# A change to a kernel

A Trainium2 kernel in Tile for eight cores. Each change is traced through the code before it is run; then its result is given, and at the end why.

## The inputs

From the reference program:

~~~python
D_MODEL = 1024
BATCH = 1
SEQ = 512
DEPTH = 1
CHUNK = 64
HEAD_DIM = 64
N_FOX_HEADS = D_MODEL // (2 * HEAD_DIM)
N_SB_HEADS = D_MODEL // (2 * HEAD_DIM)
N_HEADS = N_FOX_HEADS + N_SB_HEADS
D_FOX = N_FOX_HEADS * HEAD_DIM
D_SB = N_SB_HEADS * HEAD_DIM
D_MIX = D_FOX + D_SB
QBLOCK = 128
N_EXPERTS = 16
N_GROUPS = 4
EXPERTS_PER_GROUP = N_EXPERTS // N_GROUPS
TOP_K = 2
D_EXPERT = D_MODEL
EXPERT_BLOCK = 128
DEEPNORM_ALPHA = (2 * DEPTH) ** 0.25
DEEPNORM_BETA = (8 * DEPTH) ** -0.25
LN_EPS = 1e-5
RMS_EPS = 1e-6
N_MOD = 6
SPLIT_POINTS = (D_FOX, 2 * D_FOX, 3 * D_FOX, 4 * D_FOX, 4 * D_FOX + N_FOX_HEADS,
                4 * D_FOX + N_FOX_HEADS + D_SB, 4 * D_FOX + N_FOX_HEADS + 2 * D_SB)
N_IN = 4 * D_FOX + N_FOX_HEADS + 3 * D_SB
kernel_name = "hybrid_fox_stickbreak_grouped_moe_deepnorm"
_drawn_inputs = setup_float32
def setup_float32(seed: int = 0) -> dict:
    key = jax.random.key(0)
    ks = jax.random.split(key, 18)
    f32 = jnp.float32
    nrm = lambda k, shape, s: jax.random.normal(k, shape, f32) * s
    col_scale = jnp.concatenate([jnp.ones((2 * D_FOX,), f32), jnp.full((D_FOX,), DEEPNORM_BETA, f32),
                                 jnp.ones((D_FOX + N_FOX_HEADS + 2 * D_SB,), f32),
                                 jnp.full((D_SB,), DEEPNORM_BETA, f32)])
    return {
        "x": nrm(ks[0], (BATCH, SEQ, D_MODEL), 1.0),
        "c": nrm(ks[1], (BATCH, D_MODEL), 1.0),
        "w_mod": nrm(ks[2], (DEPTH, D_MODEL, N_MOD * D_MODEL), 0.5 * D_MODEL ** -0.5),
        "b_mod": nrm(ks[3], (DEPTH, N_MOD * D_MODEL), 0.02),
        "w_in": nrm(ks[4], (DEPTH, D_MODEL, N_IN), D_MODEL ** -0.5) * col_scale,
        "b_forget": jax.random.uniform(ks[5], (DEPTH, N_FOX_HEADS), f32, 1.0, 5.0),
        "out_norm_g": 1.0 + nrm(ks[6], (DEPTH, D_MIX), 0.02),
        "w_out": nrm(ks[7], (DEPTH, D_MIX, D_MODEL), D_MIX ** -0.5 * DEEPNORM_BETA),
        "ln1_g": 1.0 + nrm(ks[8], (DEPTH, D_MODEL), 0.02),
        "ln1_b": nrm(ks[9], (DEPTH, D_MODEL), 0.02),
        "w_router": nrm(ks[10], (D_MODEL, N_EXPERTS), D_MODEL ** -0.5),
        "b_router": nrm(ks[11], (N_EXPERTS,), 0.01),
        "w_gate": nrm(ks[12], (DEPTH, N_EXPERTS, D_MODEL, D_EXPERT), D_MODEL ** -0.5),
        "w_up": nrm(ks[13], (DEPTH, N_EXPERTS, D_MODEL, D_EXPERT), D_MODEL ** -0.5 * DEEPNORM_BETA),
        "w_down": nrm(ks[14], (DEPTH, N_EXPERTS, D_EXPERT, D_MODEL), D_EXPERT ** -0.5 * DEEPNORM_BETA),
        "ln2_g": 1.0 + nrm(ks[15], (DEPTH, D_MODEL), 0.02),
        "ln2_b": nrm(ks[16], (DEPTH, D_MODEL), 0.02),
    }
def setup_float32(seed=0):
    import zlib
    import numpy as np
    out = dict(_drawn_inputs(seed))
    spreads = {}
    factors = {'out_norm_g': 4.424, 'ln2_g': 2.874, 'ln2_b': 2.858}
    for name, (base, spread) in spreads.items():
        noise = np.random.default_rng([zlib.crc32(name.encode()), seed]).standard_normal(out[name].shape)
        drawn = base * np.exp(spread * noise) if base else spread * noise
        out[name] = __import__('jax').numpy.asarray(drawn.astype(out[name].dtype))
    for name, factor in factors.items():
        out[name] = (out[name] * factor).astype(out[name].dtype)
    return out
def setup_inputs():
    return {k: jnp.asarray(v).astype(jnp.bfloat16) for k, v in setup_float32(0).items()}
~~~

## The kernel

This version passes the check below. Parts that the changes do not touch are left out, as marked.

~~~python
from concourse import mybir
import concourse.bass as bass
from concourse.kernels.custom_comms import mesh
from concourse.dve_ops import TENSOR_MUL_SAT
bf = mybir.dt.bfloat16
f32 = mybir.dt.float32
f16 = mybir.dt.float16
ACT = mybir.ActivationFunctionType
ALU = mybir.AluOpType
AX = mybir.AxisListType
G8 = [list(range(8))]
ALPHA = 2.0 ** 0.25
NEG = -1.0e30
BIG = 3.0e38
i32 = mybir.dt.int32
u32 = mybir.dt.uint32
SYNC = mybir.DependencyInfo(mybir.DependencyClass.Sync, mybir.DependencyReason.DATA)
def input_shard_spec():
    c8 = ("core_a", "core_b", "hbm")
    return {
        "w_gate": (None, None, None, c8),
        "w_up": (None, None, None, c8),
        "w_down": (None, None, c8, None),
    }
def kernel(tc, ins, outs):
    nc = tc.nc
    ds = bass.ds
    pid = nc.partition_id()
    I = {k: ins[k] for k in ins}
    with tc.sbuf_pool(name="sb", bufs=1) as sb:
        early = tc.sbuf_pool(name="early", bufs=1)
        eb = early.__enter__()
        EARLY = {"cT", "wm1", "wm2", "bm1", "bm2", "xs", "wqk", "wv", "bfg", "uT", "qT", "kT", "vv", "gt", "lf", "m1", "m1all", "m2", "m2all", "perm", "pmask",
# ... lines 34 to 37 left out
        def T(shape, dt, name):
            return (eb0 if name in EARLY0 else eb if name in EARLY else sb).tile(shape, dt, name=name)
# ... lines 40 to 70 left out
        def ld(c, out, in_, eng=q):
            late.append(eng.dma_start(out=out, in_=in_))
            cost.append(c)
# ... lines 74 to 112 left out
        gates = [[], [], [], [], []]
        for n in range(len(late)):
# ... lines 115 to 123 left out
            else:
                tc.add_manual_dep(late[n].ins, late[m].ins.name, SYNC, reason="pace")
        first = gates[0]
        def open_gate(lst, ins):
            for d in lst:
                tc.add_manual_dep(d.ins, ins.ins.name, SYNC, reason="pace")
        gp = nc.gpsimd
# ... lines 131 to 143 left out
        def warm(ps_tile, n, after=None):
            for _ in range(n):
                mm = nc.tensor.matmul(ps_tile[:], wz[:, 0:128], wz[:], start=True, stop=True, skip_group_check=True)
                if after is not None:
                    tc.add_manual_dep(mm.ins, after.ins.name, SYNC, reason="keep the PE clock up")
                    after = None
        gp.affine_select(idb[:], onesb[:], pattern=[[1, 128]], compare_op=ALU.is_equal, fill=0.0, base=0, channel_multiplier=-1)
        nc.vector.tensor_copy(idh[:], idb[:])
        gp.affine_select(mfox[:], zb[:], pattern=[[-1, 128]], compare_op=ALU.is_ge, fill=NEG, base=0, channel_multiplier=1)
        gp.affine_select(msb[:], zb[:], pattern=[[1, 128]], compare_op=ALU.is_gt, fill=NEG, base=0, channel_multiplier=-1)
        gp.affine_select(ntri[:], nones[:], pattern=[[-1, 128]], compare_op=ALU.is_ge, fill=0.0, base=0, channel_multiplier=1)
        sc1 = T([128, 8], f32, "sc1")
        cs = T([128, 8], f16, "cs")
# ... lines 157 to 171 left out
        FB = T([128, 512], f32, "FB")
# ... lines 173 to 178 left out
        rs8 = T([128, 8, 1], f32, "rs8")
        tt8 = T([128, 8], f32, "tt8")
        ss8 = T([128, 8], f32, "ss8")
        sq8 = T([128, 8, 64], f32, "sq8")
        nc.vector.memset(smf[:], 1.0)
        gall = sb.tile([128, 4, 32], f32, name="gall")
        x1all = sb.tile([128, 4, 1024], f16, name="x1all")
        xh = sb.tile([128, 4, 512], bf, name="xh")
        cctx = tc.collective(replica_groups=G8, shared_outs=[m1all[:], m2all[:], a2r[:], x1all[:], gall[:], xh[:]], sems=6)
        cc = cctx.__enter__()
        bcast = cc.remote_dma_broadcast_einops
        with tc.psum_pool(name="ps0", bufs=1) as ps, tc.manual_schedule(engines={mybir.EngineType.PE, mybir.EngineType.Activation}):
            def bank(nm, shape, dt=f32, bufs=1):
                return ps.tile(shape, dt, name=nm, bufs=bufs)
            def xpose(k, px, js):
                for j in js:
                    nc.tensor.transpose(px[:, j * 128:(j + 1) * 128], xs[:, j, k * 128:(k + 1) * 128], idb[:])
            pxs = []
            warm(bank("pl", [128, 512], f32, 2), 5)
            for k in range(5):
                nm = ("z0", "z1", "z2", "pv", "pv")[k]
                pxs.append(bank(nm, [128, 512], bf, 2 if nm == "pv" else 1))
                xpose(k, pxs[k], (0, 1))
            warm(bank("pl", [128, 512], f32, 2), 1)
            p1 = bank("of", [128, 2])
            for j in range(2):
# ... lines 205 to 207 left out
            ev = nc.vector.tensor_copy(m1[:], p1[:])
            open_gate(first[1:], ev)
            inc = bcast(m1all[:], m1[:], remote_sem=cc.sems[0], repeat="R p f -> S p R f")
            cc.wait_inc(cc.sems[0], inc, acquire=[m1all[:]])
            sca = T([128, 8], f32, "sca")
            nc.vector.tensor_scalar(sca[:], m1all[:, 4:8, :].rearrange("p r j -> p (r j)"), 1.0, None, ALU.add)
            warm(bank("pl", [128, 512], f32, 2), 3)
            for k in range(5):
                xpose(k, pxs[k], (2, 3))
# ... lines 217 to 245 left out
            for j in range(4):
                L = 512 - j * 128
# ... lines 248 to 253 left out
            def vproj(j):
                pv = bank("pv", [128, 2, 192], f32, 2)
                for i in range(2):
                    for k in range(8):
                        nc.tensor.matmul(pv[:, i, :], uT[:, k, (2 * j + i) * 128:(2 * j + i + 1) * 128], wv[:, k, 0:192], start=(k == 0), stop=(k == 7), skip_group_check=True)
                nc.vector.tensor_copy(vv[:, 2 * j:2 * j + 2, :], pv[:])
            actx = tc.sbuf_pool(name="at", bufs=2)
            at = actx.__enter__()
            def fox_qk(i):
                L = (i + 1) * 128
                pl = bank("pl", [128, 512], f32, 2)
                nc.tensor.matmul(pl[:, i * 128:L], idb[:], mfox[:], start=True, stop=False, skip_group_check=True)
                nc.tensor.matmul(pl[:, 0:L], qT[0:64, i * 128:L], kT[0:64, 0:L], start=False, stop=True, skip_group_check=True)
                nm = at.tile([128, 1], f32, name="nm", bufs=4)
                lg = at.tile([128, 512], f32, name="lg")
                nc.vector.tensor_tensor_reduce(out=lg[:, 0:L], in0=pl[:, 0:L], in1=FB[:, 0:L], scale=-1.0, scalar=BIG, op0=ALU.add, op1=ALU.min, accum_out=nm[:])
                P = at.tile([128, L], f16, name=f"P{i}", bufs=1)
                sl = i
                nc.scalar.activation(P[:, 0:L], lg[:, 0:L], ACT.Exp, bias=nm[:], scale=-1.0, accum_out=smf[:, sl:sl + 1])
                return P
            def fox_t(i, P):
                L = (i + 1) * 128
                pt = bank("pv", [128, 512], f16, 2)
                for j in range(i + 1):
                    nc.tensor.transpose(pt[:, j * 128:(j + 1) * 128], P[:, j * 128:(j + 1) * 128], idh[:])
                PT = at.tile([128, 512], f16, name="PT")
                nc.vector.tensor_copy(PT[:, 0:L], pt[:, 0:L])
                return PT
            def fox_m(i, PT):
                for j in range(i + 1):
                    nc.tensor.matmul(of[:, i, :], PT[:, j * 128:(j + 1) * 128], vv[:, j, 0:64], start=(j == 0), stop=(j == i), skip_group_check=True)
            def sb_acc(j):
                L = 512 - j * 128
                z = pz[j]
                for j2 in range(j, 4):
                    nc.tensor.matmul(z[:, (j2 - j) * 128:L], ntri[:] if j2 == j else nones[:], spT[:, j2, j2 * 128:], start=False, stop=True, skip_group_check=True)
                nc.scalar.activation(wT[:, j, j * 128:], z, ACT.Exp)
# ... lines 291 to 324 left out
            incm = bcast(m2all[:], m2[:], remote_sem=cc.sems[1], repeat="R p f -> S p R f")
            warm(wpl, 6)
            pot = bank("pv", [128, 512], f16, 2)
            a2f = a2a[:].rearrange("p a b -> p (a b)")
            nc.vector.scalar_tensor_tensor(tt8[:], smf[:], 64e-6, smf[:], ALU.mult, ALU.mult)
            nc.scalar.activation(sq8[:, 4:8, :], os_[:], ACT.Square)
            nc.vector.tensor_reduce(ss8[:, 4:8], sq8[:, 4:8, :], AX.X, ALU.add)
            nc.scalar.activation(sq8[:, 0:4, :], of[:], ACT.Square)
            nc.vector.tensor_reduce(ss8[:, 0:4], sq8[:, 0:4, :], AX.X, ALU.add)
            tadd = nc.vector.tensor_tensor(tt8[:], tt8[:], ss8[:], ALU.add)
            nc.scalar.activation(tt8[:], tt8[:], ACT.Ln, scale=1.0 / 64)
            nc.scalar.activation(rs8[:, :, 0], tt8[:], ACT.Exp, scale=-0.5)
            with tc.issue_after(tadd.ins):
                nc.vector.tensor_tensor(gt[:], of[:], gt[:], ALU.mult)
            nc.vector.tensor_tensor(Oa[:, :, 0:64], gt[:], rs8[:, 0:4, :].to_broadcast([128, 4, 64]), ALU.mult)
            for i in range(4):
                nc.scalar.activation(Oa[:, i, 64:128], os_[:, i, :], ACT.Copy, scale=rs8[:, 4 + i, :])
            for i in range(4):
                nc.tensor.transpose(pot[:, i * 128:(i + 1) * 128], Oa[:, i, :], idh[:])
            warm(wpl, 4)
            open_gate(gates[1], nc.vector.tensor_scalar(a2f, pot[:], ongf[:], None, ALU.mult))
            actx.__exit__(None, None, None)
        early0.__exit__(None, None, None)
        inca = bcast(a2r[:], a2a[:], remote_sem=cc.sems[2], rearrange="R p S f -> S p R f")
        cc.wait_inc(cc.sems[1], incm, acquire=[m2all[:]])
        cc.wait_inc(cc.sems[2], inca, acquire=[a2r[:]])
        lb = sb
        gown = eb.tile([64, 32], f32, name="gown")
        nc.vector.memset(gown[:, 21:32], 0.0)
        eps = eb.tile([128, 1], f32, name="eps")
        eps2 = lb.tile([128, 1], f32, name="eps2")
        nc.vector.memset(eps[:], 1e-5)
        nc.vector.memset(eps2[:], 1e-5 / ALPHA ** 2)
        stri = lb.tile([128, 128], f16, name="stri")
        ones1 = lb.tile([128, 128], f16, name="ones1")
        iot = lb.tile([128, 512], f16, name="iot")
        toki = lb.tile([128, 4], i32, name="toki")
        tokr = lb.tile([128, 4], i32, name="tokr")
        tok = lb.tile([128, 4], f16, name="tok")
        esel = lb.tile([4, 4, 128], f16, name="esel")
        ones4 = lb.tile([4, 4, 128], f16, name="ones4")
        bmf = eb.tile([128, 128], f32, name="bmf")
        idf = eb.tile([128, 128], f32, name="idf")
        onek = lb.tile([128, 128], f16, name="onek")
        zer = lb.tile([128, 16], f32, name="zer")
# ... lines 370 to 372 left out
        nc.vector.memset(zer[:], 0.0)
        gp.affine_select(stri[:], ones1[:], pattern=[[-1, 128]], compare_op=ALU.is_ge, fill=0.0, base=0, channel_multiplier=1)
        nc.vector.tensor_scalar(stri[:], stri[:], -1.0, None, ALU.mult)
        gp.iota(iot[:], pattern=[[1, 512]], base=0, channel_multiplier=0, allow_small_or_imprecise_dtypes=True)
        gp.iota(toki[:], pattern=[[16, 4]], base=0, channel_multiplier=1)
        gp.iota(tokr[:], pattern=[[0, 4]], base=0, channel_multiplier=1)
        nc.vector.tensor_scalar(tokr[:], tokr[:], 4, None, ALU.logical_shift_right)
        nc.vector.tensor_scalar(tokr[:], tokr[:], 48, None, ALU.mult)
        nc.vector.tensor_tensor(tok[:], toki[:], tokr[:], ALU.add)
        gp.affine_select(esel[:], ones4[:], pattern=[[1, 4], [0, 128]], compare_op=ALU.is_equal, fill=0.0, base=0, channel_multiplier=-1)
        nc.vector.tensor_copy(idf[:], idb[:])
        nc.vector.tensor_tensor(bmf[:, 0:64], idf[:, 0:64], idf[:, 64:128], ALU.add)
        nc.vector.tensor_scalar(bmf[:, 0:64], bmf[:, 0:64], 1.0 / 1024, None, ALU.mult)
        nc.vector.tensor_copy(bmf[:, 64:128], bmf[:, 0:64])
        xow = lb.tile([128, 4, 64], f16, name="xow")
        osc = lb.tile([64, 2], f32, name="osc")
        eown = eb.tile([128, 1, 16], f32, name="eown")
        nc.vector.tensor_copy(eown[:, 0, :], idf[:, ds(pid * 16, 16)])
        onef = eb.tile([128, 1], f32, name="onef")
        nc.vector.memset(onef[:], 1.0)
        gfc = lb.tile([128, 8], f32, name="gfc")
        shp = lb.tile([128, 8], f32, name="shp")
        scp = lb.tile([128, 8], f32, name="scp")
        one1 = eb.tile([128, 1], f32, name="one1")
        nc.vector.memset(one1[:], 1.0)
        onep = eb.tile([128, 128], f16, name="onep")
        nc.vector.memset(onep[:], 1.0)
        perm = T([128, 8, 128], f16, "perm")
        for k in range(8):
            gp.affine_select(perm[:, k, :].rearrange("p (a b) -> p a b", b=16), onep[:].rearrange("p (a b) -> p a b", b=16), pattern=[[0, 8], [-8, 16]], compare_op=ALU.is_equal, fill=0.0, base=-k, channel_multiplier=1)
        pmask = T([128, 1, 8], f16, "pmask")
        gp.affine_select(pmask[:, 0, :], onep[:, 0:8], pattern=[[-16, 8]], compare_op=ALU.is_ge, fill=0.0, base=0, channel_multiplier=1)
        gp.affine_select(pmask[:, 0, :], pmask[:, 0, :], pattern=[[16, 8]], compare_op=ALU.is_ge, fill=0.0, base=15, channel_multiplier=-1)
        with tc.psum_pool(name="ps3", bufs=1) as ps, tc.sbuf_pool(name="lt", bufs=1) as lt, tc.manual_schedule(engines={mybir.EngineType.PE}):
            x1 = lt.tile([128, 512], f16, name="x1")
            u2own = lt.tile([128, 8, 64], f16, name="u2own")
            gab = lt.tile([128, 512], f32, name="gab")
            mrs = m2all[:].rearrange("p r j -> p (r j)")
            msp = lt.tile([128, 2, 32], f16, name="msp")
            nc.vector.tensor_copy(msp[:, 0, :], mrs)
            nc.vector.tensor_tensor(msp[:, 1, :], mrs, msp[:, 0, :], ALU.subtract)
            pga = ps.tile([128, 512], f32, name="pga")
            for k in range(8):
                h, j = k // 4, k % 4
                for t in range(2):
                    nc.tensor.matmul(pga[h * 64:h * 64 + 64, j * 128:(j + 1) * 128], msp[:, t, k:k + 1].to_broadcast([128, 64]), idh[:], start=(j == 0 and t == 0), stop=(j == 3 and t == 1), skip_group_check=True)
            nc.scalar.activation(gab[:], pga[:], ACT.Identity, bias=one1[:])
            r1 = lt.tile([128, 512], f32, name="r1")
            py = ps.tile([128, 512], f32, name="py")
# ... lines 422 to 425 left out
            ppm = ps.tile([128, 8, 16], f32, name="ppm")
# ... lines 427 to 429 left out
            pms = lt.tile([128, 2, 8, 8], f32, name="pms")
# ... lines 431 to 435 left out
            bsp = lt.tile([128, 8], f32, name="bsp")
# ... lines 437 to 439 left out
            shf = lt.tile([128, 8], f32, name="shf")
            l1f = lb.tile([128, 2, 8, 1], f32, name="l1f")
# ... lines 442 to 448 left out
            wrs = lt.tile([128, 8, 2, 16], f16, name="wrs")
            wrf = lt.tile([128, 8, 16], f32, name="wrf")
            wrb = lt.tile([128, 8, 16], f32, name="wrb")
# ... lines 452 to 456 left out
            lgt = ps.tile([64, 16], f32, name="plg")
            for k in range(8):
                nc.tensor.matmul(lgt[:], shf[:, k:k + 1].to_broadcast([128, 64]), wrb[:, k, :], start=(k == 0), stop=False)
            pm = lt.tile([64, 5], f32, name="pm")
            nc.vector.memset(pm[:, 0:1], 0.0)
            mxt = lt.tile([64, 8], f32, name="mxt")
            nc.vector.memset(mxt[:], 1.0e38)
            mv = lt.tile([128, 2], f32, name="mv")
            mv2 = lt.tile([128, 2], f32, name="mv2")
            rstd = lt.tile([128, 1], f32, name="rstd")
            nmr = lt.tile([128, 1], f32, name="nmr")
            sqj = lt.tile([128, 512], f32, name="sqj")
# ... lines 469 to 471 left out
            pmv = ps.tile([128, 2], f32, name="pmv")
# ... lines 473 to 477 left out
            nc.scalar.activation(rstd[:], rstd[:], ACT.Exp, scale=-0.5)
            open_gate(gates[2], nc.vector.tensor_scalar(x1[:], r1[:], mv2[:, 0:1], rstd[:], ALU.subtract, ALU.mult))
            inc = 0
            for h in range(2):
                for j in range(4):
                    inc += bcast(x1all[:, j, h * 512:(h + 1) * 512], x1[h * 64 + 16 * j:h * 64 + 16 * j + 16, :], remote_sem=cc.sems[3], repeat="R p f -> S (R p) f")
            pxt = ps.tile([128, 2, 4, 64], f16, name="pxt")
            pxv = pxt[:].rearrange("p h k t -> p k h t")
# ... lines 486 to 488 left out
            for k in range(8):
                for t in range(2):
                    nc.tensor.matmul(lgt[:], u2own[:, k, :], wrs[:, k, t, :], start=False, stop=(k == 7 and t == 1))
            sow = lt.tile([128, 2, 4, 16], f32, name="sow")
            for t, v in enumerate((scp, shp)):
                nc.vector.tensor_tensor(sow[:, t], v[:].rearrange("p (k o) -> p k o", o=1)[:, 4:8].to_broadcast([128, 4, 16]), eown[:].to_broadcast([128, 4, 16]), ALU.mult)
            pso = ps.tile([64, 2], f32, name="pso")
            for t in range(2):
                nc.tensor.matmul(pso[:, t:t + 1], sow[:, t].rearrange("p k a -> p (k a)"), onef[:], start=True, stop=True, skip_group_check=True)
            nc.vector.tensor_copy(osc[:], pso[:])
            warm(py, 11)
            nmx = lt.tile([64, 1], f32, name="nmx")
            pr = lt.tile([64, 16], f32, name="pr")
            sm = lt.tile([64, 1], f32, name="sm")
# ... lines 503 to 505 left out
            sel = lt.tile([64, 4, 4], f32, name="sel")
            sl = sel[:].rearrange("p a b -> p (a b)")
            nc.vector.scalar_tensor_tensor(sl, pr[:], sm[:], br[:], ALU.mult, ALU.add)
            pp = lt.tile([64, 4, 6], f32, name="pp")
# ... lines 510 to 512 left out
            gs = lt.tile([64, 4], f32, name="gs")
            nc.vector.tensor_reduce(gs[:], pp[:], AX.X, ALU.max)
            gm = lt.tile([64, 1], f32, name="gm")
            nc.vector.tensor_reduce(gm[:], gs[:], AX.X, ALU.max)
            eq = lt.tile([64, 4], f32, name="eq")
            nc.vector.tensor_scalar(eq[:], gs[:], gm[:], -NEG, ALU.is_equal, ALU.mult)
            nc.vector.tensor_tensor_scan(pm[:, 1:5], eq[:], eq[:], 0.0, ALU.max, ALU.max)
            Mb = lt.tile([64, 4, 1], f32, name="Mb")
            nc.vector.tensor_tensor(Mb[:, :, 0], pm[:, 1:5], pm[:, 0:4], ALU.subtract)
            selm = lt.tile([64, 4, 4], f32, name="selm")
            nc.vector.scalar_tensor_tensor(selm[:], Mb[:].to_broadcast([64, 4, 4]), NEG, sel[:], ALU.add, ALU.add)
            nc.vector.tensor_scalar(gown[:, 16:20], Mb[:, :, 0], 0.0, None, ALU.is_gt)
            mx = lt.tile([64, 8], f32, name="mx")
# ... lines 526 to 528 left out
            rp = lt.tile([64, 16], f32, name="rp")
            nc.vector.match_replace(rp[:], mxt[:], sf, 3.0e30)
            gdone = nc.vector.scalar_tensor_tensor(gown[:, 0:16], rp[:], 3.0e30, pr[:], ALU.is_equal, ALU.mult, accum_out=gown[:, 20:21])
            open_gate(gates[3], gdone)
            inc2 = 0
            for j in range(4):
                inc2 += bcast(gall[:, j, :], gown[16 * j:16 * j + 16, :], remote_sem=cc.sems[4], repeat="R p f -> S (R p) f")
            cc.wait_inc(cc.sems[3], inc, acquire=[x1all[:]])
            cc.wait_inc(cc.sems[4], inc2, acquire=[gall[:]])
            nc.vector.tensor_copy(xow[:].rearrange("p j (k a) -> p j k a", a=16), x1all[:, :, ds(pid * 128, 128)].rearrange("p j (a k) -> p j k a", k=8)[:, :, 4:8, :])
        early.__exit__(None, None, None)
        with tc.psum_pool(name="ps4", bufs=1) as ps, tc.sbuf_pool(name="mo", bufs=1) as mo, tc.manual_schedule(engines={mybir.EngineType.PE}):
            PG = [ps.tile([128, 512], f32, name=f"pg{i}") for i in range(2)]
            PU = [ps.tile([128, 512], f32, name=f"pu{i}") for i in range(2)]
            PY = [ps.tile([128, 512], f32, name=f"py{i}") for i in range(2)]
            xsT = mo.tile([128, 8, 1024], bf, name="xsT")
            GB = mo.tile([128, 4, 1024], bf, name="GB")
            CW = (5, 3)
            ych = [mo.tile([128, 1024, CW[h]], bf, name=f"y{h}") for h in range(2)]
            Mh = mo.tile([128, 4, 4], f16, name="Mh")
            evg = nc.vector.tensor_copy(Mh[:], gall[:, :, 16:20].rearrange("p j g -> p g j"))
            pc = ps.tile([128, 2, 16], f32, name="mi")
            nc.tensor.matmul(pc[:, 0, :], ones1[:], Mh[:].rearrange("p g j -> p (g j)"), start=True, stop=True, skip_group_check=True)
            nc.tensor.matmul(pc[:, 1, :], stri[:], Mh[:].rearrange("p g j -> p (g j)"), start=False, stop=True, skip_group_check=True)
            warm(PY[0], 5)
            incl = mo.tile([128, 16], f32, name="incl")
            nc.vector.tensor_tensor_scan(incl[:], pc[:, 0, :], zer[:], 0.0, ALU.add, ALU.add)
            ctl = mo.tile([1, 8], i32, name="ctl")
            pt_ = mo.tile([128, 4, 4], f32, name="pt_")
            nc.vector.tensor_tensor(pt_[:].rearrange("p g j -> p (g j)"), pc[:, 1, :], incl[:], ALU.add)
            nc.vector.tensor_tensor(pt_[:], pt_[:], Mh[:], ALU.mult)
            pos = mo.tile([128, 4], f32, name="pos")
            nc.vector.tensor_reduce(pos[:], pt_[:].rearrange("p g j -> p j g"), AX.X, ALU.add)
            P = mo.tile([128, 4, 512], f16, name="P")
# ... lines 563 to 566 left out
            cn = mo.tile([1, 4], f32, name="cn")
            nc.vector.tensor_copy(cn[:], ev)
            nc.vector.tensor_tensor(cn[:, 1:4], ev[:, 1:4], ev[:, 0:3], ALU.subtract)
            nc.vector.tensor_scalar(cn[:], cn[:], 1.0, None, ALU.max)
            nc.vector.tensor_copy(ctl[:, 0:4], cn[:])
            pxo = [PU[1][0:64, 0:256], PG[1][0:64, 0:256]]
            for j in range(4):
                for h in range(2):
                    nc.tensor.matmul(pxo[h], xow[:, j, :], P[:, j, h * 256:h * 256 + 256], start=(j == 0), stop=(j == 3))
            xos = mo.tile([64, 512], bf, name="xos")
            xoa = nc.scalar.activation(xos[:, 256:512], pxo[1], ACT.Identity, bias=osc[:, 1:2], scale=osc[:, 0:1])
            xoe = nc.vector.tensor_scalar(xos[:, 0:256], pxo[0], osc[:, 0:1], osc[:, 1:2], ALU.mult, ALU.add)
            tc.declare_no_dep(xoe.ins, xoa.ins, reason="other columns of the same tile")
            incx = 0
            for k in range(4):
                incx += bcast(xh[:, k, :], xos[16 * k:16 * k + 16, :], remote_sem=cc.sems[5], repeat="R p f -> S (R p) f")
            cc.wait_inc(cc.sems[5], incx, acquire=[xh[:]])
            with tc.issue_after(xoe.ins):
                gp.memset(xsT[:, :, 512:1024], 0.0)
                gp.memset(GB[:, :, 512:1024], 0.0)
            g4 = mo.tile([128, 4, 4], f16, name="g4")
            g4f = mo.tile([128, 4, 4], f32, name="g4f")
            nc.vector.tensor_reduce(g4f[:], gall[:, :, 0:16].rearrange("p j (g e) -> p j e g", e=4), AX.X, ALU.add)
            rg = mo.tile([128, 4, 1], f32, name="rg")
            nc.vector.reciprocal(rg[:], gall[:, :, 20:21])
            nc.vector.tensor_tensor(g4[:], g4f[:], rg[:].to_broadcast([128, 4, 4]), ALU.mult)
            pgs = ps.tile([4, 512], f32, name="mi")
            for j in range(4):
                nc.tensor.matmul(pgs[:], g4[:, j, :], P[:, j, :], start=(j == 0), stop=(j == 3))
            gsT = mo.tile([4, 512], f16, name="gsT")
            nc.vector.tensor_copy(gsT[:], pgs[:])
            def gate_bcast(e):
                pb = PY[e % 2]
                nc.tensor.matmul(pb[:], esel[:, e, :], gsT[:], start=True, stop=True)
                nc.scalar.activation(GB[:, e, 0:512], pb[:], ACT.Copy)
            for e in range(4):
                gate_bcast(e)
            for k in range(4):
                px = (PG if k % 2 == 0 else PU)[k // 2 % 2]
                for j in range(4):
                    nc.tensor.matmul(px[:], x1all[:, j, :].rearrange("p (a k) -> p k a", k=8)[:, k, :], P[:, j, :], start=(j == 0), stop=(j == 3))
                if k % 2 == 0:
                    lastv = nc.vector.tensor_scalar(xsT[:, k, 0:512], px[:], scp[:, k:k + 1], shp[:, k:k + 1], ALU.mult, ALU.add)
                else:
                    lastx = nc.scalar.activation(xsT[:, k, 0:512], px[:], ACT.Identity, bias=shp[:, k:k + 1], scale=scp[:, k:k + 1])
                    if k == 1:
                        open_gate(gates[4], lastx)
            cctx.__exit__(None, None, None)
            with tc.issue_after(lastx.ins):
                nc.scalar.preload_act_table_set("silu_and_others")
            nreg, ain, vin = [None] * 4, [None] * 4, [None] * 4
            sP, sV, sA = [0] * 4, [0] * 4, [0] * 4
            def ld_size(eng, lst, g):
                n = eng.value_load(ctl[0:1, g:g + 1], min_val=1, max_val=512)
                lst[g] = eng.shape_register(g)
                eng.move_shape([lst[g]], [[(1, n), (1, 1), (1, 1), (1, 1)]])
            def ld_start(eng, lst, g):
                lst[g] = eng.value_load(ctl[0:1, 3 + g:4 + g], min_val=0, max_val=512)
            def ld_later(g, e, silu, mul):
                gg = g + 1 + e // 2 if g == 0 else 3
                if (g, e) in ((0, 0), (0, 2), (1, 0)):
                    ld_size(nc.tensor, nreg, gg)
                    with tc.issue_after(silu.ins):
                        ld_size(nc.scalar, ain, gg)
                    with tc.issue_after(mul.ins):
                        ld_size(nc.vector, vin, gg)
                elif (g, e) in ((0, 1), (0, 3), (1, 1)):
                    with tc.issue_after(silu.ins):
                        ld_start(nc.scalar, sA, gg)
                    if gg > 1:
                        with tc.issue_after(mul.ins):
                            ld_start(nc.vector, sV, gg)
            ld_size(nc.tensor, nreg, 0)
            with tc.issue_after(lastx.ins):
                ld_size(nc.scalar, ain, 0)
            with tc.issue_after(lastv.ins):
                ld_size(nc.vector, vin, 0)
                ld_start(nc.vector, sV, 1)
            with tc.issue_after(lastv.ins):
                for g in (2, 3):
                    ld_start(nc.gpsimd, sP, g)
            Pown = mo.tile([128, 4, 64], f16, name="Pown")
            nc.vector.tensor_copy(Pown[:], P[:, :, ds(pid * 64, 64)])
            z = ps.tile([128, 512], f32, name="z")
            zv = [z[:, 0:320].rearrange("p (t c) -> p t c", c=5), z[:, 320:512].rearrange("p (t c) -> p t c", c=3)]
            idxp = mo.tile([128, 4], u32, name="idxp")
            Pp = mo.tile([128, 4, 4, 128], f16, name="Pp")
            last = {}
            def stage(g):
                if g == 0:
                    return [xsT[:, k, 0:512] for k in range(4)] + [xh[:, k, :] for k in range(4)], GB[:, :, 0:512]
                xg = mo.tile([128, 8, 512], bf, name="xg", bufs=2)
                gbt = mo.tile([128, 4, 512], bf, name="gbt", bufs=2)
                if g == 1:
                    nc.vector.tensor_copy(xg[:], xsT[:, :, ds(sV[g], 512)])
                    nc.vector.tensor_copy(gbt[:], GB[:, :, ds(sV[g], 512)])
                else:
                    gp.tensor_copy(xg[:], xsT[:, :, ds(sP[g], 512)])
                    gp.tensor_copy(gbt[:], GB[:, :, ds(sP[g], 512)])
                return [xg[:, k, :] for k in range(8)], gbt[:]
            def gate_up(g, e, src, gb, hT):
                sr = nreg[g]
                pg = PG[e % 2]
                for k in range(8):
                    nc.tensor.matmul(pg[:].shape_from_register(sr), wg[:, 4 * g + e, k, :], src[k].shape_from_register(sr), start=(k == 0), stop=(k == 7))
                pu = PU[e % 2]
                for k in range(8):
                    nc.tensor.matmul(pu[:].shape_from_register(sr), wu[:, 4 * g + e, k, :], src[k].shape_from_register(sr), start=(k == 0), stop=(k == 7))
                si = mo.tile([128, 512], bf, name="si", bufs=3)
                last["silu"] = nc.scalar.activation(si[:].shape_from_register(ain[g]), pg[:].shape_from_register(ain[g]), ACT.Silu)
                nc.vector.custom_op(TENSOR_MUL_SAT, out=si[:].shape_from_register(vin[g]), in0=si[:].shape_from_register(vin[g]), in1=gb[:, e, :].shape_from_register(vin[g]), s0=BIG, s1=-BIG)
                mul = nc.vector.custom_op(TENSOR_MUL_SAT, out=hT[:, e, :].shape_from_register(vin[g]), in0=pu[:].shape_from_register(vin[g]), in1=si[:].shape_from_register(vin[g]), s0=BIG, s1=-BIG)
                ld_later(g, e, last["silu"], mul)
            def down(g, c, py, hT, on_dve):
                sr = nreg[g]
                for e in range(4):
                    nc.tensor.matmul(py[:].shape_from_register(sr), wd[:, 4 * g + e, c * 128:(c + 1) * 128], hT[:, e, :].shape_from_register(sr), start=(e == 0), stop=(e == 3))
                yo = ych[c // 5]
                if on_dve:
                    ev = nc.vector.tensor_scalar(yo[:, ds(sV[g], 512), c % 5], py[:], gfc[:, c:c + 1], None, ALU.mult)
                else:
                    ev = last["ev"] = nc.scalar.activation(yo[:, ds(sA[g], 512), c % 5], py[:], ACT.Copy, scale=gfc[:, c:c + 1])
                for oc, o in evs:
                    if oc != c:
                        tc.declare_no_dep(ev.ins, o.ins, reason="other columns of the same tile")
                evs.append((c, ev))
            evs = []
            hT = mo.tile([128, 4, 512], bf, name="hT", bufs=2)
            srcg = stage(0)
            nc.vector.tensor_copy(xsT[:, 4:8, 0:512], xh[:])
            nxt = stage(1)
            for e in range(4):
                gate_up(0, e, *srcg, hT)
            for g in range(3):
                srcg = nxt
                if g < 2:
                    nxt = stage(g + 2)
                hn = mo.tile([128, 4, 512], bf, name="hT", bufs=2)
                for e, cs_ in enumerate(((0, 5), (1, 6), (2, 7), (3, 4))):
                    gate_up(g + 1, e, *srcg, hn)
                    for n, c in enumerate(cs_):
                        down(g, c, PY[n], hT, c >= 5)
                hT = hn
                if g == 0:
                    for j in range(4):
                        nc.vector.tensor_copy(Pp[:, j].rearrange("p i (r a) -> p i r a", a=16), P[:, j, :].rearrange("p (r i a) -> p i r a", i=4, a=16))
            rvt = mo.tile([128, 8, 512], bf, name="xg", bufs=2)
            rvf = rvt[:].rearrange("p a f -> p (a f)")
            rv = [rvf[:, 0:2560].rearrange("p (r t) -> p r t", r=8), rvf[:, 2560:4096].rearrange("p (r t) -> p r t", r=8)]
            fat = mo.tile([128, 4, 1024], bf, name="xg", bufs=2)
            ctx2 = tc.collective(replica_groups=G8, shared_outs=[rvt[:], fat[:]], sems=6)
            c2 = ctx2.__enter__()
            for n, c in enumerate((5, 0, 6, 1, 7, 2, 3, 4)):
                down(3, c, (PG + PU + PY)[n % 6], hT, c >= 5 or c == 3)
            with tc.issue_after(last["ev"].ins):
                nc.scalar.preload_act_table_set("natural_log_exp_and_others")
            pzr = ps.tile([128, 8, 64], f32, name="mi")
            for c in range(8):
                for j in range(4):
                    nc.tensor.matmul(pzr[:, c, :], x1all[:, j, c * 128:(c + 1) * 128], Pown[:, j, :], start=(c == 0 and j == 0), stop=(j == 3), skip_group_check=True)
            zrun = mo.tile([128, 2, 512], f32, name="gbt", bufs=2)
            zr = zrun[:, 0].rearrange("p (c t) -> p c t", t=64)
            un = zrun[:, 1]
            nc.vector.tensor_tensor(zr, pzr, l1f[:, 0].to_broadcast([128, 8, 64]), ALU.mult)
            nc.vector.tensor_tensor(zr, zr, l1f[:, 1].to_broadcast([128, 8, 64]), ALU.add)
            pix = PG[1][:, 0:4]
            for i in range(4):
                for j in range(4):
                    nc.tensor.matmul(pix[:, i:i + 1], Pp[:, j, i, :], tok[:, j:j + 1], start=(i == 0 and j == 0), stop=(j == 3), skip_group_check=True)
            nc.vector.tensor_copy(idxp[:], pix)
            zs = mo.tile([128, 8, 64], f16, name="zs")
            sq = mo.tile([128, 8, 64], f16, name="sq")
            zt, st, se = PY[0], PY[1], PU[0]
            for h in (1, 0):
                c0, c1 = (0, 5) if h == 0 else (5, 8)
                cr = list(range(c0, c1))
                inc = c2.remote_dma_broadcast_einops(rv[h], ych[h][:, 0:512, :].rearrange("p a c -> p (a c)"), remote_sem=c2.sems[h], rearrange="R p (S t) -> S p R t")
                c2.wait_inc(c2.sems[h], inc, acquire=[rv[h]])
                if h:
                    warm(PG[0], 5)
                for R in range(8):
                    nc.tensor.matmul(zv[h].rearrange("p t c -> p (t c)"), idb[:], rv[h][:, R, :], start=(h == 1 and R == 0), stop=(R == 7), skip_group_check=True)
                nc.vector.tensor_tensor(zs[:, c0:c1], zv[h].rearrange("p t c -> p c t"), zr[:, c0:c1], ALU.add)
                nc.scalar.activation(sq[:, c0:c1], zs[:, c0:c1], ACT.Square)
                for d in range(2):
                    for c in cr:
                        nc.tensor.matmul(st[64 * d:64 * d + 64, 0:1], zs[:, c, :], onek[:, 0:1], start=(c == 5), stop=(c == 4), skip_group_check=True)
                for c in cr:
                    d = c // 4
                    nc.tensor.matmul(zt[64 * d:64 * d + 64, (c % 4) * 128:(c % 4) * 128 + 128], zs[:, c, :], idh[:], start=True, stop=True, skip_group_check=True)
                for d in range(2):
                    for c in cr:
                        nc.tensor.matmul(se[64 * d:64 * d + 64, 0:1], sq[:, c, :], onek[:, 0:1], start=(c == 5), stop=(c == 4), skip_group_check=True)
            mn = mo.tile([128, 1], f32, name="mn")
            va = mo.tile([128, 2], f32, name="va")
            rs = mo.tile([128, 1], f32, name="rs")
            fo = mo.tile([128, 512], bf, name="fo")
# ... lines 764 to 783 left out
~~~

## The check

Each version is built for the chip and then run in the instruction-level simulator with its race detector on. The run must end, and the outputs must be finite and agree with the reference within bounds. A version can fail by a data race, a semaphore race, a deadlock, NaN or inf, wrong values, a read of memory that it has not written, or a refusal by the build. The simulator fills memory that was never written with NaN and refuses most reads of bytes that still belong to an earlier tile. Tile gives a tile its slot at its first write; tiles of one tag take their slots in the order in which the code first writes them, while other ready work may be reordered; a deadlock over slots is found when the kernel is built.

## Change 1, to the kernel above

~~~diff
--- before.py
+++ after.py
@@ -179,11 +179,12 @@
         rs8 = T([128, 8, 1], f32, "rs8")
         tt8 = T([128, 8], f32, "tt8")
         ss8 = T([128, 8], f32, "ss8")
-        sq8 = T([128, 8, 64], f32, "sq8")
         nc.vector.memset(smf[:], 1.0)
         gall = sb.tile([128, 4, 32], f32, name="gall")
         x1all = sb.tile([128, 4, 1024], f16, name="x1all")
-        xh = sb.tile([128, 4, 512], bf, name="xh")
+        NL = 2
+        NR = 8 - NL
+        xh = sb.tile([128, NR, 512], bf, name="xh")
         cctx = tc.collective(replica_groups=G8, shared_outs=[m1all[:], m2all[:], a2r[:], x1all[:], gall[:], xh[:]], sems=6)
         cc = cctx.__enter__()
         bcast = cc.remote_dma_broadcast_einops
@@ -327,6 +328,7 @@
             pot = bank("pv", [128, 512], f16, 2)
             a2f = a2a[:].rearrange("p a b -> p (a b)")
             nc.vector.scalar_tensor_tensor(tt8[:], smf[:], 64e-6, smf[:], ALU.mult, ALU.mult)
+            sq8 = at.tile([128, 512], f32, name="lg")[:].rearrange("p (s d) -> p s d", d=64)
             nc.scalar.activation(sq8[:, 4:8, :], os_[:], ACT.Square)
             nc.vector.tensor_reduce(ss8[:, 4:8], sq8[:, 4:8, :], AX.X, ALU.add)
             nc.scalar.activation(sq8[:, 0:4, :], of[:], ACT.Square)
@@ -384,8 +386,8 @@
         nc.vector.tensor_tensor(bmf[:, 0:64], idf[:, 0:64], idf[:, 64:128], ALU.add)
         nc.vector.tensor_scalar(bmf[:, 0:64], bmf[:, 0:64], 1.0 / 1024, None, ALU.mult)
         nc.vector.tensor_copy(bmf[:, 64:128], bmf[:, 0:64])
-        xow = lb.tile([128, 4, 64], f16, name="xow")
-        osc = lb.tile([64, 2], f32, name="osc")
+        xow = lb.tile([128, 4, 16 * NR], f16, name="xow")
+        osc = lb.tile([16 * NR, 2], f32, name="osc")
         eown = eb.tile([128, 1, 16], f32, name="eown")
         nc.vector.tensor_copy(eown[:, 0, :], idf[:, ds(pid * 16, 16)])
         onef = eb.tile([128, 1], f32, name="onef")
@@ -489,10 +491,10 @@
             for k in range(8):
                 for t in range(2):
                     nc.tensor.matmul(lgt[:], u2own[:, k, :], wrs[:, k, t, :], start=False, stop=(k == 7 and t == 1))
-            sow = lt.tile([128, 2, 4, 16], f32, name="sow")
+            sow = lt.tile([128, 2, NR, 16], f32, name="sow")
             for t, v in enumerate((scp, shp)):
-                nc.vector.tensor_tensor(sow[:, t], v[:].rearrange("p (k o) -> p k o", o=1)[:, 4:8].to_broadcast([128, 4, 16]), eown[:].to_broadcast([128, 4, 16]), ALU.mult)
-            pso = ps.tile([64, 2], f32, name="pso")
+                nc.vector.tensor_tensor(sow[:, t], v[:].rearrange("p (k o) -> p k o", o=1)[:, NL:8].to_broadcast([128, NR, 16]), eown[:].to_broadcast([128, NR, 16]), ALU.mult)
+            pso = ps.tile([16 * NR, 2], f32, name="pso")
             for t in range(2):
                 nc.tensor.matmul(pso[:, t:t + 1], sow[:, t].rearrange("p k a -> p (k a)"), onef[:], start=True, stop=True, skip_group_check=True)
             nc.vector.tensor_copy(osc[:], pso[:])
@@ -535,7 +537,7 @@
                 inc2 += bcast(gall[:, j, :], gown[16 * j:16 * j + 16, :], remote_sem=cc.sems[4], repeat="R p f -> S (R p) f")
             cc.wait_inc(cc.sems[3], inc, acquire=[x1all[:]])
             cc.wait_inc(cc.sems[4], inc2, acquire=[gall[:]])
-            nc.vector.tensor_copy(xow[:].rearrange("p j (k a) -> p j k a", a=16), x1all[:, :, ds(pid * 128, 128)].rearrange("p j (a k) -> p j k a", k=8)[:, :, 4:8, :])
+            nc.vector.tensor_copy(xow[:].rearrange("p j (k a) -> p j k a", a=16), x1all[:, :, ds(pid * 128, 128)].rearrange("p j (a k) -> p j k a", k=8)[:, :, NL:8, :])
         early.__exit__(None, None, None)
         with tc.psum_pool(name="ps4", bufs=1) as ps, tc.sbuf_pool(name="mo", bufs=1) as mo, tc.manual_schedule(engines={mybir.EngineType.PE}):
             PG = [ps.tile([128, 512], f32, name=f"pg{i}") for i in range(2)]
@@ -569,16 +571,16 @@
             nc.vector.tensor_tensor(cn[:, 1:4], ev[:, 1:4], ev[:, 0:3], ALU.subtract)
             nc.vector.tensor_scalar(cn[:], cn[:], 1.0, None, ALU.max)
             nc.vector.tensor_copy(ctl[:, 0:4], cn[:])
-            pxo = [PU[1][0:64, 0:256], PG[1][0:64, 0:256]]
+            pxo = [PU[1][0:16 * NR, 0:256], PG[1][0:16 * NR, 0:256]]
             for j in range(4):
                 for h in range(2):
                     nc.tensor.matmul(pxo[h], xow[:, j, :], P[:, j, h * 256:h * 256 + 256], start=(j == 0), stop=(j == 3))
-            xos = mo.tile([64, 512], bf, name="xos")
+            xos = mo.tile([16 * NR, 512], bf, name="xos")
             xoa = nc.scalar.activation(xos[:, 256:512], pxo[1], ACT.Identity, bias=osc[:, 1:2], scale=osc[:, 0:1])
             xoe = nc.vector.tensor_scalar(xos[:, 0:256], pxo[0], osc[:, 0:1], osc[:, 1:2], ALU.mult, ALU.add)
             tc.declare_no_dep(xoe.ins, xoa.ins, reason="other columns of the same tile")
             incx = 0
-            for k in range(4):
+            for k in range(NR):
                 incx += bcast(xh[:, k, :], xos[16 * k:16 * k + 16, :], remote_sem=cc.sems[5], repeat="R p f -> S (R p) f")
             cc.wait_inc(cc.sems[5], incx, acquire=[xh[:]])
             with tc.issue_after(xoe.ins):
@@ -594,23 +596,21 @@
             for j in range(4):
                 nc.tensor.matmul(pgs[:], g4[:, j, :], P[:, j, :], start=(j == 0), stop=(j == 3))
             gsT = mo.tile([4, 512], f16, name="gsT")
-            nc.vector.tensor_copy(gsT[:], pgs[:])
+            open_gate(gates[4], nc.vector.tensor_copy(gsT[:], pgs[:]))
             def gate_bcast(e):
                 pb = PY[e % 2]
                 nc.tensor.matmul(pb[:], esel[:, e, :], gsT[:], start=True, stop=True)
                 nc.scalar.activation(GB[:, e, 0:512], pb[:], ACT.Copy)
-            for e in range(4):
-                gate_bcast(e)
-            for k in range(4):
-                px = (PG if k % 2 == 0 else PU)[k // 2 % 2]
+            for k in range(NL):
+                px = (PG[0], PU[0])[k]
                 for j in range(4):
                     nc.tensor.matmul(px[:], x1all[:, j, :].rearrange("p (a k) -> p k a", k=8)[:, k, :], P[:, j, :], start=(j == 0), stop=(j == 3))
-                if k % 2 == 0:
+                if k == 0:
                     lastv = nc.vector.tensor_scalar(xsT[:, k, 0:512], px[:], scp[:, k:k + 1], shp[:, k:k + 1], ALU.mult, ALU.add)
                 else:
                     lastx = nc.scalar.activation(xsT[:, k, 0:512], px[:], ACT.Identity, bias=shp[:, k:k + 1], scale=scp[:, k:k + 1])
-                    if k == 1:
-                        open_gate(gates[4], lastx)
+            for e in range(4):
+                gate_bcast(e)
             cctx.__exit__(None, None, None)
             with tc.issue_after(lastx.ins):
                 nc.scalar.preload_act_table_set("silu_and_others")
@@ -646,7 +646,6 @@
                 for g in (2, 3):
                     ld_start(nc.gpsimd, sP, g)
             Pown = mo.tile([128, 4, 64], f16, name="Pown")
-            nc.vector.tensor_copy(Pown[:], P[:, :, ds(pid * 64, 64)])
             z = ps.tile([128, 512], f32, name="z")
             zv = [z[:, 0:320].rearrange("p (t c) -> p t c", c=5), z[:, 320:512].rearrange("p (t c) -> p t c", c=3)]
             idxp = mo.tile([128, 4], u32, name="idxp")
@@ -654,7 +653,7 @@
             last = {}
             def stage(g):
                 if g == 0:
-                    return [xsT[:, k, 0:512] for k in range(4)] + [xh[:, k, :] for k in range(4)], GB[:, :, 0:512]
+                    return [xsT[:, k, 0:512] for k in range(NL)] + [xh[:, k, :] for k in range(NR)], GB[:, :, 0:512]
                 xg = mo.tile([128, 8, 512], bf, name="xg", bufs=2)
                 gbt = mo.tile([128, 4, 512], bf, name="gbt", bufs=2)
                 if g == 1:
@@ -675,7 +674,7 @@
                 si = mo.tile([128, 512], bf, name="si", bufs=3)
                 last["silu"] = nc.scalar.activation(si[:].shape_from_register(ain[g]), pg[:].shape_from_register(ain[g]), ACT.Silu)
                 nc.vector.custom_op(TENSOR_MUL_SAT, out=si[:].shape_from_register(vin[g]), in0=si[:].shape_from_register(vin[g]), in1=gb[:, e, :].shape_from_register(vin[g]), s0=BIG, s1=-BIG)
-                mul = nc.vector.custom_op(TENSOR_MUL_SAT, out=hT[:, e, :].shape_from_register(vin[g]), in0=pu[:].shape_from_register(vin[g]), in1=si[:].shape_from_register(vin[g]), s0=BIG, s1=-BIG)
+                mul = last["mul"] = nc.vector.custom_op(TENSOR_MUL_SAT, out=hT[:, e, :].shape_from_register(vin[g]), in0=pu[:].shape_from_register(vin[g]), in1=si[:].shape_from_register(vin[g]), s0=BIG, s1=-BIG)
                 ld_later(g, e, last["silu"], mul)
             def down(g, c, py, hT, on_dve):
                 sr = nreg[g]
@@ -693,10 +692,12 @@
             evs = []
             hT = mo.tile([128, 4, 512], bf, name="hT", bufs=2)
             srcg = stage(0)
-            nc.vector.tensor_copy(xsT[:, 4:8, 0:512], xh[:])
-            nxt = stage(1)
+            gp.tensor_copy(xsT[:, NL:8, 0:512], xh[:])
             for e in range(4):
                 gate_up(0, e, *srcg, hT)
+                if e == 0:
+                    with tc.issue_after(last["mul"].ins):
+                        nxt = stage(1)
             for g in range(3):
                 srcg = nxt
                 if g < 2:
@@ -707,9 +708,11 @@
                     for n, c in enumerate(cs_):
                         down(g, c, PY[n], hT, c >= 5)
                 hT = hn
-                if g == 0:
-                    for j in range(4):
-                        nc.vector.tensor_copy(Pp[:, j].rearrange("p i (r a) -> p i r a", a=16), P[:, j, :].rearrange("p (r i a) -> p i r a", i=4, a=16))
+                if g == 1:
+                    with tc.issue_after(last["mul"].ins):
+                        for j in range(4):
+                            nc.vector.tensor_copy(Pp[:, j].rearrange("p i (r a) -> p i r a", a=16), P[:, j, :].rearrange("p (r i a) -> p i r a", i=4, a=16))
+                        nc.vector.tensor_copy(Pown[:], P[:, :, ds(pid * 64, 64)])
             rvt = mo.tile([128, 8, 512], bf, name="xg", bufs=2)
             rvf = rvt[:].rearrange("p a f -> p (a f)")
             rv = [rvf[:, 0:2560].rearrange("p (r t) -> p r t", r=8), rvf[:, 2560:4096].rearrange("p (r t) -> p r t", r=8)]
@@ -734,8 +737,8 @@
                 for j in range(4):
                     nc.tensor.matmul(pix[:, i:i + 1], Pp[:, j, i, :], tok[:, j:j + 1], start=(i == 0 and j == 0), stop=(j == 3), skip_group_check=True)
             nc.vector.tensor_copy(idxp[:], pix)
-            zs = mo.tile([128, 8, 64], f16, name="zs")
-            sq = mo.tile([128, 8, 64], f16, name="sq")
+            zss = mo.tile([128, 4, 8, 64], f16, name="gbt", bufs=2)
+            zs, sq = zss[:, 0], zss[:, 1]
             zt, st, se = PY[0], PY[1], PU[0]
             for h in (1, 0):
                 c0, c1 = (0, 5) if h == 0 else (5, 8)
~~~

### Trace

1. The hunks, in order.
 - Hunk 1: drops the `sq8` tile, adds `NL = 2`, `NR = 6`, and grows `xh` to `[128, 6, 512]`, a shared output of `cctx`.
 - Hunk 2: `sq8` becomes a view of a fifth tile of tag `lg` in pool `at` (2 slots).
 - Hunk 3: `xow` is `[128, 4, 96]`, `osc` is `[96, 2]`.
 - Hunk 4: `sow` is `[128, 2, 6, 16]`, `pso` is `[96, 2]`, and the columns are `NL:8`.
 - Hunk 5: the `xow` copy takes k from 2 to 7.
 - Hunk 6: `pxo` is 96 partitions of PU[1] and PG[1], `xos` is `[96, 512]`, and six broadcasts run on `cc.sems[5]`.
 - Hunk 7: `gates[4]` opens at the `gsT` copy; two local x chunks use PG[0] and PU[0]; `gate_bcast` comes after them.
 - Hunks 8, 12: `Pown` and `Pp` are written at g == 1, behind `last["mul"]`.
 - Hunks 9, 10: `stage(0)` takes 2 + 6 chunks, and `last["mul"]` is recorded.
 - Hunk 11: the `xh` copy into `xsT` goes to GpSimd, and `stage(1)` goes behind the first `mul`.
 - Hunk 13: `zs` and `sq` become views of a third kind of tile in tag `gbt` (2 slots).

2. `sq8` in tag `lg`. `fox_qk` writes four `lg` tiles, slots 0, 1, 0, 1, each `[128, 512]` f32, 2048 bytes. The new one has the same shape and takes the slot of i = 2. Could its first write, `activation(sq8[:, 4:8, :], os_[:], ACT.Square)`, wait for ever, with ACT in manual order? The slot is freed by the `Exp` that reads `lg` for i = 2. The `PT` and `fox_m` work that makes `of` needs that Exp, and `of` is read right after this Square, so the Exp belongs to earlier attention work. The calls themselves are in left-out lines. Both halves are written before their `tensor_reduce` reads: slots 4 to 7 from `os_`, 0 to 3 from `of`. `actx.__exit__` comes after the last read. No cycle is visible.

3. Index map of the remote half. The local path reads `x1all` columns d = 8·a + k with a from 0 to 127, so partition a of chunk k holds column 8a + k. On core R, `ds(pid * 128, 128)` with `"(a k) -> k a"` gives d = 128R + 8a' + k. That is a = 16R + a', the partition `"S (R p) f"` writes. For first k = 2: `xow` columns 0 to 15, `xos` rows 0 to 15, `xh[:, 0, :]`. Middle k = 5: rows 48 to 63, `xh[:, 3, :]`. Last k = 7: rows 80 to 95, `xh[:, 5, :]`. `stage(0)` lists xsT chunks 0 and 1, then `xh` 0 to 5, eight in all, in the order `wg[..., k, :]` expects.

4. Scale and bias. `sow[:, t]` is v[:, 2:8] spread over 16 and masked by `eown`, which is 1 where p = 16·pid + a. The sum over partitions gives row 16·(k−2) + a the value v[16·pid + a, k], matching `xos` row for row. `pso` is 96 partitions by 2 columns. The second `start=True` clears bits but not data, as the Trainium skill says of PSUM, and nothing accumulates afterwards, so column 0 survives. The operands `sow[:, t]` of 96 columns and `onef` agree over 128 rows.

5. `pxo` banks. The matmuls write 96 partitions × 256 fp32 in each of two separate banks, with start at j = 0 and stop at j = 3. The two interleaved groups do not share a bank, so no `first_mm` hits the other. `xoa` reads PG[1] on ACT, and `xoe` reads PU[1] on DVE. Their `declare_no_dep` covers disjoint columns of `xos`, 256:512 and 0:256. The next writers of those banks are `gate_up(0, 1)`, in PG[1] and PU[1], which Tile orders after the reads. All 96 rows and 512 columns of `xos` are written before the DMAs.

6. Semaphore 5. `for k in range(NR): incx += bcast(...)` sums six increments, and one `wait_inc` takes the sum. Is there an intermediate wait that a mixture of completions could meet? There is none; only the full total is awaited. `xh[:]` is acquired whole, and its six chunks cover it.

7. Gate 4. The late DMAs now wait for the DVE copy of `gsT`. That copy needs `pgs`, hence `g4`, `P` and `gall`. Could it need a weight or `xh` that such a DMA blocks? Nothing in that chain does. The gate is pacing only, and no printed line makes it order a buffer.

8. Reordered x chunks and gate rows. k = 0 uses PG[0] and DVE, k = 1 uses PU[0] and ACT; both names `lastv` and `lastx` are bound. The four `GB` copies on ACT now follow `lastx`, while the silu preload is only asked to come after `lastx`. A `Copy` may then run with the silu set active. The Trainium skill's ScalarE page says copy and identity are in every set, so that gives the same value. `GB[:, e, 0:512]` is written for all e before the traced reads.

9. `gp.tensor_copy(xsT[:, NL:8, 0:512], xh[:])`. Both operands are SBUF bf16 of shape `[128, 6, 512]`, and GpSimd reaches them. xsT is then complete: chunk 0 by DVE, chunk 1 by ACT, 2 to 7 here, 512:1024 by memset. `stage(1)` on DVE reads `ds(sV[1], 512)`, at most 0:1024, and overlaps all of these, so Tile makes it wait. `stage(2)` on GpSimd follows its own engine's writes. The GPSIMD page warns of cores reading what another core wrote; here each partition maps to itself, and Tile supplies the semaphores. GpSimd's copy needs nothing from a later DVE op.

10. `stage(1)` behind `mul`. It is traced after e = 0, when `vin[1]` has been loaded by `ld_later` and `sV[1]` earlier. Is `nxt` defined at `srcg = nxt`? Yes, by e == 0. The xg slots stay in order: stage 1, 2, 3, `rvt`, `fat` take 0, 1, 0, 1, 0. Stage 3 waits for `gate_up(1, *)`, which sits in the g = 0 trip before it. The added edge goes back to mul(0, 0), which never reads xg. No cycle.

11. `Pp` and `Pown`. They are written in trip g == 1 after `gate_up(2, 3)`; `P` has one slot in `mo` and is still live. Readers are `pzr` (`Pown`) and `pix` (`Pp`), both traced after the loop. Written before read.

12. `zss`. Its size is 4·8·64·2 = 4096 bytes; `gbt` is 4·512·2 = 4096 and `zrun` 2·512·4 = 4096. The tag's order is stage 1, 2, 3, `zrun`, `zss`: slots 0, 1, 0, 1, 0. Can `zss` wait for ever? Its slot is stage 3's, last read by the DVE products of `gate_up(3, *)`, all before `down(3, ...)`. `zrun` waits for stage 2's, read in `gate_up(2, *)`. `zr` is written before `zs` is, in code order, and the two live together in two slots. Halves 2 and 3 of `zss` are unwritten, and no printed line reads them. For h = 1, columns 5 to 7 of `zs` and `sq` are written and read, then 0 to 4. The tail is left out; any other use of the tag there cannot be judged.

13. Space. `xh` adds 2048 bytes, `xow` 256, and `sow` 256 in `lt` only. Removed are `sq8` (2048) and `zs` + `sq` (2048 in `mo`). In the expert phase the net is at most +256 bytes. The total cannot be formed with tiles left out.

14. Weighing. No certain fault was found. The riskiest new access is the write of `zs` into the `gbt` slot beside the live `zrun`. It is closed by the last readers of stage 3's tile lying in `gate_up(3, *)`, ahead of `down(3, ...)`. What remains is space and the unseen tail. The forecast is that the version passes.

Verdict before the run: it passes the check (chance of passing: 83 in 100).

### Result

The version read memory that it had not written, or went out of bounds.

~~~text
concourse.bass_interp.WorkerFailure: Worker process crashed during simulation: 1 (exit code 1), 2 (exit code 1), 3 (exit code 1), 4 (exit code 1), 5 (exit code 1), 6 (exit code 1), 7 (exit code 1), 8 (exit code 1)
Worker 1 raised RuntimeError: Attempt to read data for psum tensor pg1_903 (id: 43) accessed memory that's potentially conflicting with
- py_715 (line 423, id: 36)
(The other workers' errors are in this exception's `raised`, and on stderr.)
~~~

## Trying a fix

The message reports a read of `pg1_903` (id 43), the tile `PG[1]`, over bytes still owned by `py_715` (id 36, line 423) of the closed pool `ps3`. `down(3, 0, ...)` takes n = 1, so `PG[1]`; its matmuls write only the columns in `nreg[3]`, but its ACT evacuation reads all of `py[:]`, 128 by 512. Before the change, local chunks k = 2 and 3 had filled `PG[1]` and `PU[1]` entirely. Now `px = (PG[0], PU[0])[k]` skips both: `pxo` covers 96 partitions by 256 columns, and `gate_up` covers register-sized columns. `PU[1]` has the same slip at n = 3. A repair must fill both banks before group 3. Four gate broadcasts plus two local chunks are six full-bank writes for six banks, so spreading the broadcasts adds no instruction.

~~~diff
--- before.py
+++ after.py
@@ -599,5 +599,5 @@
             open_gate(gates[4], nc.vector.tensor_copy(gsT[:], pgs[:]))
             def gate_bcast(e):
-                pb = PY[e % 2]
+                pb = (PY[0], PY[1], PG[1], PU[1])[e]
                 nc.tensor.matmul(pb[:], esel[:, e, :], gsT[:], start=True, stop=True)
                 nc.scalar.activation(GB[:, e, 0:512], pb[:], ACT.Copy)
~~~

Every bank that `down` reads whole now gets a finite 128 by 512 write first: `PG[0]` and `PU[0]` from x chunks, the other four from gate rows. The new writes to `PG[1]` and `PU[1]` wait for `xoa` and `xoe`, whose inputs precede them, and `gate_up(0, 1)` waits for the copies. No space or count changes. The left-out tail, which may use `zs` and `sq`, and the later `gbt` reuse remain the risk. Chance of passing: 88 in 100.

The patched version passed the check.

The pass confirms that full-width writes to PG[1] and PU[1] quiet the check; it was not run on a chip. The stale tail values stay as meaningless as before. `gate_up(0, 1)` now waits for two `GB` copies. "A repair must fill both banks" is too strong: shaping the evacuation by register looks possible but is untried. The message does not name `down(3, 0, ...)`. The PU[1] half was not tested alone.

## Why change 1 failed

The rule that decides the case is stated in the section on the check: most reads of bytes that still belong to an earlier tile are refused.

What protected the wide evacuation before the change was the pair of removed writes to `px[:]`, for k = 2 and k = 3.

A chip would not be harmed. Group 3's tail lands at column 512 and beyond of `ych`, and only `ych[h][:, 0:512, :]` is sent (this assumes group starts are running counts; those lines are left out).

The trace in hindsight. Step 8 went wrong. It noted "k = 0 uses PG[0] and DVE, k = 1 uses PU[0] and ACT" and checked the names and the activation table, but never asked what the removed chunks k = 2 and k = 3 had done for PG[1] and PU[1].

Step 5 came nearest: "The next writers of those banks are `gate_up(0, 1)`, in PG[1] and PU[1]". It treated the order between accesses as the only question and left unnoticed that those writes are register-sized.

No step visited the reads in `down(3, c, (PG + PU + PY)[n % 6], ...)`. Setting `py[:].shape_from_register(sr)` beside the evacuation's plain `py[:]`, then listing the full-width writers of each of the six banks, leaves PG[1] and PU[1] with none. The patched version gives each of them one.

Step 14 therefore ranked the `gbt` slot as the riskiest access and missed the bank. The byte counts of step 13 and the slot orders of steps 10 and 12 hold on recount.

To carry over. When a change removes or narrows a write to a tile, in PSUM or in SBUF, list every later read of that tile wider than its remaining writes, register-shaped matmuls included, and name the write that covers the rest.
